# A change to a kernel

A Trainium2 kernel in raw Bass. Each change is traced through the code before it is run; then its result is given, and at the end why.

## The inputs

From the reference program:

~~~python
D_MODEL = 1024
BATCH = 1
SEQ = 256
DEPTH = 2
F32 = jnp.float32
CHUNK = 64
N_EVEN = (DEPTH + 1) // 2
N_ODD = DEPTH // 2
NORM_EPS = 1e-6
A_Q_HEADS = 8
A_KV_HEADS = 2
A_GROUP = A_Q_HEADS // A_KV_HEADS
A_HEAD_DIM = D_MODEL // 16
A_WINDOW = 128
A_WINDOW_CHUNKS = A_WINDOW // CHUNK
B_HEADS = 4
B_DK = D_MODEL // 8
B_DV = D_MODEL // 8
C_HEADS = 8
C_DK = D_MODEL // 16
C_DV = D_MODEL // 16
C_CONV = 4
D_HEADS = 4
D_DK = D_MODEL // 16
D_DV = D_MODEL // 8
ROPE_BASE = 10000.0
MOE_GROUPS = 4
MOE_EXPERTS_PER_GROUP = 8
MOE_TOP_K = 2
MOE_HIDDEN = D_MODEL // 8
EVEN_SPLITS = (A_Q_HEADS * A_HEAD_DIM, A_KV_HEADS * A_HEAD_DIM, A_KV_HEADS * A_HEAD_DIM,
               B_HEADS * B_DK, B_HEADS * B_DK, B_HEADS * B_DV, B_HEADS * B_DV)
EVEN_IN = sum(EVEN_SPLITS)
EVEN_MIX = A_Q_HEADS * A_HEAD_DIM + B_HEADS * B_DV
C_QKV = C_HEADS * (2 * C_DK + C_DV)
ODD_IN = sum(ODD_SPLITS)
ODD_MIX = C_HEADS * C_DV + D_HEADS * D_DV
~~~

The reference program's inputs, by name, type and shape:

~~~text
x: float32 [1, 256, 1024]
mix_norm: float32 [2, 1024]
moe_norm: float32 [2, 1024]
ev_w_in: float32 [1, 1024, 2816]
ev_w_out: float32 [1, 1024, 1024]
a_q_gain: float32 [1, 64]
a_k_gain: float32 [1, 64]
a_sinks: float32 [1, 8]
b_lb_logits: float32 [3, 512]
b_out_gain: float32 [1, 128]
od_w_in: float32 [1, 1024, 3600]
od_w_out: float32 [1, 1024, 1024]
c_conv_w: float32 [1, 4, 1536]
c_a_log: float32 [1, 8]
c_dt_bias: float32 [1, 8]
c_out_gain: float32 [1, 64]
d_out_gain: float32 [1, 4, 128]
d_out_bias: float32 [1, 4, 128]
moe_w_rg: float32 [2, 1024, 4]
moe_b_rg: float32 [2, 4]
moe_w_re: float32 [2, 1024, 32]
moe_b_re: float32 [2, 32]
moe_w_gate: float32 [2, 4, 8, 1024, 128]
moe_w_up: float32 [2, 4, 8, 1024, 128]
moe_w_down: float32 [2, 4, 8, 128, 1024]
~~~

## The kernel

This version passes the check below. Parts that the changes do not touch are left out, as marked.

~~~python
from contextlib import ExitStack
import numpy as np
import concourse.bass as bass
from concourse import mybir
F32 = mybir.dt.float32
F32R = mybir.dt.float32r
U8 = mybir.dt.uint8
ALU = mybir.AluOpType
ACT = mybir.ActivationFunctionType
AX = mybir.AxisListType.X
P = 128
T = 256
NT = T // P
D = 1024
KT = D // P
CH = 64
# ... lines 17 to 24 left out
C_ID, C_TRIU, C_SLOW, C_STRIU, C_ONES, C_NEG, C_IOTA = (i * P for i in range(7))
# ... lines 26 to 34 left out
LEVELS = (1, 2, 4, 8, 16, 32, 64)
# ... lines 36 to 42 left out
def constant_table():
    c = np.zeros((P, C_END), np.float32)
    s, t = np.arange(P)[:, None], np.arange(P)[None, :]
# ... lines 46 to 50 left out
    c[:, C_NEG:C_NEG + P] = np.where(s <= t, 0.0, NEG)
    c[:, C_IOTA:C_IOTA + P] = t
    tt = np.arange(T)[None, :]
    for h in range(4):
        log_gamma = np.log(1.0 - 2.0 ** (-5.0 - h))
        dec = np.where(tt >= s, np.exp(np.maximum(tt - s, 0) * log_gamma), 0.0) * 64.0 ** -0.5
        c[:, C_DEC + h * T:C_DEC + (h + 1) * T] = dec
    freq = (10000.0 ** (-np.arange(0, 64, 2, dtype=np.float32) / 64)).astype(np.float32)
    for i in range(NT):
        ang = (np.arange(P, dtype=np.float32)[:, None] + i * P) * freq[None, :]
        c[:, C_COS + 32 * i:C_COS + 32 * (i + 1)] = np.cos(ang)
        c[:, C_SIN + 32 * i:C_SIN + 32 * (i + 1)] = np.sin(ang)
    c[:, C_SEL] = np.arange(P) < 64
    c[:, C_SEL + 1] = np.arange(P) >= 64
    c[:, C_LOW8:C_LOW8 + 64] = (np.arange(8)[None, :] < np.arange(8)[:, None]).ravel()
    c[:, C_LOW4:C_LOW4 + 16] = (np.arange(4)[None, :] < np.arange(4)[:, None]).ravel()
    c[:, C_HEAD:C_HEAD + 512] = np.arange(512)[None, :] // 64 == np.arange(P)[:, None]
    c[:, C_BLK:C_BLK + 4] = np.arange(4)[None, :] == np.arange(P)[:, None] // CAP
# ... lines 69 to 76 stand in the diff
ODD_CHUNKS = [("feat", 0, 384), ("feat", 384, 384), ("feat", 768, 384), ("feat", 1152, 384),
              ("tok", 1920, 384), ("tok", 2304, 384), ("tok", 2688, 384), ("tok", 3072, 384),
              ("tok", 1536, 384), ("tok", 3456, 144)]
# ... lines 80 to 85 left out
def program(nc, x, mix_norm, moe_norm, ev_w_in, ev_w_out, a_q_gain, a_k_gain, a_sinks, b_lb_logits,
# ... lines 87 to 90 left out
    with ctx:
        base = (nc.sbuf_base + 31) // 32 * 32
        top = [base]
        def at(name, shape, off, dt=F32):
            return nc.alloc_sbuf_tensor_at(name, shape, dt, offset=off)
# ... lines 96 to 109 left out
        CT = sb("CT", [P, C_END])
        MK = sb("MK", [P, len(LEVELS), P], U8)
        MKC = sb("MKC", [P, 6, CH], U8)
# ... lines 113 to 119 left out
        gb = top[0]
        top[0] += D * 4
        DGR = at("DGR", [P, NT, P], gb)
# ... lines 123 to 127 left out
        ident = CT[:, C_ID:C_ID + P]
        def mask(level):
            return MK[:, level, :]
# ... lines 131 to 140 left out
        ht = m.at
        HTH = m.take("HTH", [P, KT, T], F32R)
        HTL = m.take("HTL", [P, KT, T], F32R)
# ... lines 144 to 150 stand in the diff
        TB = m.take("TB", [P, NT, 1024])
        TQ = m.take("TQ", [P, 4, T])
# ... lines 153 to 158 left out
        ML = m.take("ML", [P, 2, 4 * T])
        PTS = at("PTS", [P, NT, 8, P], mix + (2 * 768 + 2 * 1024 + 4 * T) * 4)
# ... lines 161 to 165 left out
        SQA = at("SQA", [P, NT, 640], hh)
        KD = at("KD", [P, NT, 2, 2, 64], hh + NT * 640 * 4)
        SB = at("SB", [P, NT, 8, P], hh)
        SQB = at("SQB", [P, NT, 4, P], gb)
        VS = ROWS[:, :]
        m = Map(mix, END)
        TM = m.take("TM", [P, NT, 2064])
        cb = m.at
        CB = m.take("CB", [P, 12, T + 4])
# ... lines 175 to 177 left out
        U = m.take("U", [P, NT, 8, 64])
        R1 = m.take("R1", [P, 8, 64])
# ... lines 180 to 191 stand in the diff
        QTD = at("QTD", [P, 4, T], ub)
        m = Map(ov, ov + 2 * UNITS * UNIT * 4)
        QRD = m.take("QRD", [P, NT, 8, 64])
        TMP = m.take("TMP", [P, NT, 8, 64])
        SQD = m.take("SQD", [P, NT, 512])
        ATD = m.take("ATD", [P, 4, 384])
        SPW = at("SPW", [P, 3 * D], gb)
        m = Map(ht + 8192, hh)
        PTR = m.take("PTR", [P, QUADS, T], F32R)
        HL = at("HL", [P, NT, D], hh, F32R)
        m = Map(mix, END)
# ... lines 203 to 217 left out
        PS = ctx.enter_context(nc.psum_tensor("PS", [P, 8, 512], F32))
        sems = {}
        cnt = {}
        def sem(name):
            if name not in sems:
                sems[name] = ctx.enter_context(nc.semaphore(name))
            return sems[name]
        def done(ins, name, n=1):
            ins.then_inc(sem(name), n)
            cnt[name] = cnt.get(name, 0) + n
            return cnt[name]
        def linker(eng, name):
            def link(ins, also=None):
                if also is not None:
                    eng.wait_ge(sem(also), done(ins, also))
                else:
                    eng.wait_ge(sem(name), done(ins, name))
# ... lines 235 to 282 left out
        D_PIECES = [(0, 2, 6), (1, 3, 7)]
        C_PIECES = [(2, 0, 0), (3, 1, 1)]
        def residual_ready(eng, n, tile=1):
# ... lines 286 to 288 left out
            else:
                eng.wait_ge(sem("proj_ev"), outs_before[layer, "out", 2] + 1 + tile)
# ... lines 291 to 309 left out
        def _(sp):
# ... lines 311 to 329 left out
            def chunks_in(l, what):
                w = (w_in if what == "in" else w_out)[l]
                for c, (_, c0, n) in enumerate(CHUNKS[l] if what == "in" else OUT_CHUNKS):
# ... lines 333 to 341 left out
                    src = w[0, :, c0:c0 + n].rearrange("(k p) n -> p k n", p=P)
                    if i == 0:
                        sp.dma_start(raw[:, 0:2], src[:, 0:2]).then_inc(sem("first"), 16)
                        raw, src = raw[:, 2:], src[:, 2:]
                    sp.dma_start(raw, src).then_inc(sem(f"landed{s}"), 16)
            def experts_in(l):
                def load(kind, q, j, m):
                    g, e = divmod(4 * q + j, E)
                    if m < 2:
                        src = (moe_w_gate, moe_w_up)[m][l, g, e].rearrange("(p k) f -> p (k f)", p=P)
                        sp.dma_start(gate_up_raw(q, j)[:, m * D:(m + 1) * D], src).then_inc(sem(f"{kind}{q % 2}"), 16)
# ... lines 353 to 450 left out
            for i in range(NT):
                for b in range(2):
# ... lines 453 to 456 left out
                    cs = slice(512 * b, 512 * b + 512)
                    sp.dma_start(ov_[:, i, cs], X[:, i, cs]).then_inc(sem("out"), 16)
# ... lines 459 to 491 left out
        def project(pe, layer, what, c):
            kind, _, w = (CHUNKS[layer] if what == "in" else OUT_CHUNKS)[c]
            n_out = NT if kind == "tok" else w // P
            if bank_free(layer, what, c, n_out):
                pe.wait_ge(sem("proj_ev"), bank_free(layer, what, c, n_out))
# ... lines 497 to 500 left out
        def project_unit(pe, layer, what, c, j):
# ... lines 502 to 510 left out
                for kk in range(2):
                    k = 2 * j + kk
                    for n in range(n_out):
# ... lines 514 to 518 left out
                        else:
                            cs = slice(n * P, (n + 1) * P)
# ... lines 521 to 551 left out
        def rsqrt(pool, link, name, out, ss, tmp, scale, n=1, rows=slice(0, P)):
# ... lines 553 to 558 left out
        proj_total = {0: outs_before[0, "out", 0], 1: outs_before[1, "out", 0]}
        N_PAR = 17
        @block.gpsimd
        def _(pool):
# ... lines 563 to 566 left out
            def param(dst, src):
                pool.dma_start(dst, src).then_inc(sem("par_in"), 16)
# ... lines 569 to 580 left out
            pool.dma_start(MKF[:, :, :], masks).then_inc(sem("mk_in"), 16)
# ... lines 582 to 594 left out
            n_par += param(RB[:, :, 0:G], moe_b_rg.rearrange("(o l) n -> o l n", o=1).to_broadcast([P, 2, G]))
            n_par += param(RB[:, :, G:], moe_b_re.rearrange("(o l) n -> o l n", o=1).to_broadcast([P, 2, G * E]))
            for l in range(2):
                pool.dma_start(RW[:, l, :, 0:G], moe_w_rg[l].rearrange("(k p) n -> p k n", p=P)).then_inc(sem("rw_in"), 16)
# ... lines 599 to 608 stand in the diff
            pool.wait_ge(sem("pt"), 2)
            for l in range(2):
# ... lines 611 to 614 left out
            for L in range(2, 9):
                if L == 6:
                    pool.wait_ge(sem("sumsq"), 1)
                    rsqrt(pool, link, "root", ARS, ASS, ASS, 1.0 / 64)
# ... lines 619 to 621 left out
                if L <= 6:
# ... lines 623 to 626 left out
                    ref = v[:, :, h - 1:h].to_broadcast([P, n, h])
                    done(nc.gpsimd.tensor_tensor(out=dv[:, :, h:], in0=v[:, :, h:], in1=ref, op=ALU.subtract), "b_d")
                    done(nc.gpsimd.tensor_tensor(out=dv[:, :, 0:h], in0=ref, in1=v[:, :, 0:h], op=ALU.subtract), "b_d")
                elif L == 7:
                    v, dv = (a.rearrange("p (n c) -> p n c", c=P) for a in (bf, d))
                    done(nc.gpsimd.tensor_copy(dv[:, :, CH:], v[:, :, CH:]), "b_d")
                    done(nc.gpsimd.tensor_tensor(out=dv[:, :, 0:CH], in0=v[:, :, CH - 1:CH].to_broadcast([P, 8, CH]),
                                                 in1=v[:, :, 0:CH], op=ALU.subtract), "b_d")
                else:
                    v, dv = LB[:, :, :], d.rearrange("p (h t) -> p h t", h=4)
                    sh = [P, 4, CH]
                    bl = BL01.unsqueeze(2)
                    link(nc.gpsimd.tensor_tensor(out=bl, in0=v[:, :, 63:64], in1=v[:, :, 127:128], op=ALU.add))
                    nc.gpsimd.tensor_copy(dv[:, :, 128:192], v[:, :, 128:192])
                    nc.gpsimd.tensor_tensor(out=dv[:, :, 192:256], in0=v[:, :, 192:256],
                                            in1=v[:, :, 191:192].to_broadcast(sh), op=ALU.add)
                    done(nc.gpsimd.tensor_tensor(out=dv[:, :, 64:128], in0=v[:, :, 127:128].to_broadcast(sh),
                                                 in1=v[:, :, 64:128], op=ALU.subtract), "b_d")
                    done(nc.gpsimd.tensor_tensor(out=dv[:, :, 0:64], in0=bl.to_broadcast(sh),
                                                 in1=v[:, :, 0:64], op=ALU.subtract), "b_d")
            for i in range(NT):
                pool.wait_ge(sem("sumsq"), 2 + i)
                b4 = slice(4 * i, 4 * i + 4)
                rsqrt(pool, link, "root", BRS[:, b4], BSS[:, b4], BSS[:, b4], 1.0 / 128)
# ... lines 651 to 659 left out
            pool.dma_start(DG[:, :], d_out_gain.rearrange("o h n -> o (h n)")[0].partition_broadcast(P)).then_inc(sem("dg_in"), 16)
            pool.dma_start(DB[:, :], d_out_bias.rearrange("o h n -> o (h n)")[0].partition_broadcast(P)).then_inc(sem("dg_in"), 16)
# ... lines 662 to 668 stand in the diff
            xr = TM[:, :, 528:1040].rearrange("p i (h n) -> p i h n", n=64)
            x1, x2 = xr[:, :, :, 0:32], xr[:, :, :, 32:64]
            cos, sin = (CT[:, c:c + 64].rearrange("p (i n) -> p i n", i=2).unsqueeze(2).to_broadcast([P, 2, 8, 32])
# ... lines 672 to 681 left out
            pool.wait_ge(sem("sumsq"), 4)
            link(nc.gpsimd.tensor_tensor(out=CRK, in0=CSS, in1=NH[:, 0:32], op=ALU.pow))
# ... lines 684 to 696 stand in the diff
                done(nc.gpsimd.tensor_tensor(out=COS_[:, c4], in0=COS_[:, c4], in1=NH[:, 0:4], op=ALU.pow), "root")
            if stop == 3:
# ... lines 699 to 701 left out
        def _(act):
            link = linker(act, "act_step")
            def norm(n):
                for i in range(NT):
                    if n == 0:
                        act.wait_ge(sem(f"x_in{i}"), 16)
                        done(nc.scalar.activation(H[:, i, :], X[:, i, :], ACT.Square, scale=1.0 / 32,
                                                  accum_out=MSQ[:, 2 * i:2 * i + 1]), "ms")
                        continue
                    for b in range(2):
                        act.wait_ge(sem("comb_x"), 4 * PARTS - 3 + 2 * i + b)
                        cs = slice(512 * b, 512 * b + 512)
                        done(nc.scalar.activation(H[:, i, cs], X[:, i, cs], ACT.Square, scale=1.0 / 32,
                                                  accum_out=MSQ[:, 2 * i + b:2 * i + b + 1]), "ms")
            def norm_hi(layer, kb):
                for k in (2 * kb, 2 * kb + 1):
                    act.wait_ge(sem("hT_ps"), 12 * layer + k + 1)
                    done(nc.scalar.activation(HTH[:, k, :], PS[:, NORM_BANK[k], 0:T], ACT.Copy,
                                              scale=GC[:, KT * layer + k:KT * layer + k + 1]), "hT_hi")
            def lhs_hi(n, pieces):
                for at, kb, bank in pieces:
                    act.wait_ge(sem("hT_ps"), 12 * (n // 2) + 8 + at + 1)
                    done(nc.scalar.activation(HTH[:, 2 * kb:2 * kb + 2, :], PS[:, bank, :].rearrange("p (k t) -> p k t", k=2),
                                              ACT.Copy), "hT_hi")
# ... lines 726 to 762 left out
            def out_split(layer, n):
                c, j = OUT_UNITS[layer][n]
                split_hi(act, slot_of[layer, "out", c], j)
            def router_input(l):
# ... lines 767 to 771 left out
                def squares(c):
                    _, c0, w = OUT_CHUNKS[c]
                    for i in range(NT):
                        act.wait_ge(sem("proj_ev"), outs_before[l, "out", c] + i + 1)
# ... lines 776 to 791 left out
            def moe(l):
# ... lines 793 to 795 left out
                def gathered(g):
                    w = T if g < G else SPILL
                    for u in range(5):
                        t = 5 * ((G + 1) * l + NTH[g]) + u
                        act.wait_ge(sem("g_ps"), t + 1)
                        src = PS[:, 6 + t % 2, :]
# ... lines 802 to 858 left out
            act.wait_ge(sem("pt"), done(nc.scalar.activation(GC, PS[:, 7, 0:2 * KT], ACT.Copy), "pt"))
# ... lines 860 to 871 left out
            def log_forget():
                act.wait_ge(sem("proj_ev"), outs_before[0, "in", 3])
# ... lines 874 to 880 left out
            def qk_squares():
                act.wait_ge(sem("proj_ev"), outs_before[0, "in", 5])
# ... lines 883 to 891 left out
            def swapped_values():
                act.wait_ge(sem("proj_ev"), outs_before[0, "in", 5])
# ... lines 894 to 903 left out
            def probs_T(i):
                act.wait_ge(sem("a_PT"), 2 * i + 2)
                b = (4, 2)[i]
                done(nc.scalar.activation(PTS[:, i, :, :], PS[:, b:b + 2, :].rearrange("p a (h t) -> p (a h) t", t=P), ACT.Copy),
                     "a_PTS")
            def own_state():
                act.wait_ge(sem("b_cp"), 7)
                act.wait_ge(sem("b_mm"), 8)
                done(nc.scalar.activation(AT[0:64, :, :, CH:].rearrange("p i h t -> p (i h) t"),
                                          PS[0:64, 7, :].rearrange("p (n t) -> p n t", n=8), ACT.Copy), "b_off")
            def first_state():
                act.wait_ge(sem("b_mm"), 9)
                done(nc.scalar.activation(AXB[:, :, :], PS[:, 6, :].rearrange("p (h t) -> p h t", h=4), ACT.Copy), "b_off")
            def squares(i):
                act.wait_ge(sem("b_O"), i + 1)
                done(nc.scalar.activation(SQB[:, i, :, :], PS[:, 7 - i, :].rearrange("p (h n) -> p h n", h=4), ACT.Square), "b_sq")
            def output_gate():
                act.wait_ge(sem("proj_ev"), proj_total[0])
# ... lines 922 to 926 left out
            evacuate(0, 2)
            split(3, 3)
# ... lines 929 to 935 stand in the diff
            split(5, 2, 3)
            b_exp(3)
# ... lines 938 to 985 left out
            def layer1_early(c):
                if 2 <= c < 6:
                    conv_tanh(c - 2)
                if c == 6:
# ... lines 990 to 994 left out
                    done(nc.scalar.activation(SQC[:, :, :], SL[:, 0:8, :], ACT.Square), "c_sqc")
# ... lines 996 to 1002 left out
            def layer1_middle(c, j):
                if (c, j) == (8, 1):
                    for b in range(2):
                        act.wait_ge(sem("d_T"), b + 1)
                        done(nc.scalar.activation(QTD[:, 2 * b:2 * b + 2, :], PS[:, 6 + b, :].rearrange("p (a t) -> p a t", a=2),
                                                  ACT.Copy), "d_QT")
            in_projection(1, len(CHUNKS[1]), layer1_early, layer1_middle)
            evacuate(1, len(CHUNKS[1]) - 1)
# ... lines 1011 to 1028 stand in the diff
                done(nc.scalar.activation(U[:, i, 4 * g:4 * g + 4, :],
                                          PS[:, 2 * i + g, o:o + 256].rearrange("p (h n) -> p h n", h=4), ACT.Copy), "c_Us")
            def squares(i, g, n):
# ... lines 1032 to 1056 stand in the diff
            solved(1, 0, 3)
            squares(1, 0, 2)
            out_split(1, 2)
            solved(1, 1, 4)
            squares(0, 1, 3)
            out_split(1, 3)
            squares(1, 1, 4)
            lhs_hi(3, C_PIECES[0:1])
            out_split(1, 4)
            out_split(1, 5)
            lhs_hi(3, C_PIECES[1:2])
            for n in range(6, 12):
                out_split(1, n)
# ... lines 1070 to 1074 left out
        def _(dve):
# ... lines 1076 to 1099 left out
            def lhs_lo(n, pieces):
                for at, kb, bank in pieces:
                    dve.wait_ge(sem("hT_hi"), 12 * (n // 2) + 8 + at + 1)
                    done(tt(HTL[:, 2 * kb:2 * kb + 2, :], PS[:, bank, :].rearrange("p (k t) -> p k t", k=2),
                            HTH[:, 2 * kb:2 * kb + 2, :].bitcast(F32), SUB), "hT_lo")
# ... lines 1105 to 1114 left out
            def out_split(layer, n):
                c, j = OUT_UNITS[layer][n]
                split_lo(dve, slot_of[layer, "out", c], j)
# ... lines 1118 to 1135 left out
            def moe(l):
# ... lines 1137 to 1241 left out
                def y_lo(t):
                    for b in range(2):
                        dve.wait_ge(sem("y_hi"), 2 * (PARTS * l + t) + b + 1)
                        cs = slice(512 * b, 512 * b + 512)
# ... lines 1246 to 1315 left out
            def keys_and_queries():
                dve.wait_ge(sem("proj_ev"), outs_before[0, "in", 3])
# ... lines 1318 to 1322 left out
            def first_factors():
                dve.wait_ge(sem("b_rst"), 1)
                m1 = odd(ML[:, 1, :])
# ... lines 1326 to 1340 left out
            def normed_keys():
                dve.wait_ge(sem("root"), 1)
# ... lines 1343 to 1377 left out
            def b_place(L):
# ... lines 1379 to 1382 left out
                m1 = mask(L - 1).rearrange("p (m c) -> p m c", c=c)[:, :, c // 2:]
# ... lines 1384 to 1389 left out
            def gated_rows(i):
                dve.wait_ge(sem("root"), 2 + i)
# ... lines 1392 to 1454 left out
            def conv(c):
                dve.wait_ge(sem("proj_ev"), outs_before[1, "in", c] + 3)
                for tap in range(4):
                    for b in range(3 * c, 3 * c + 3):
                        w = PT[:, tap * 12 + b:tap * 12 + b + 1]
                        src = CB[:, b, tap:tap + T]
# ... lines 1461 to 1477 left out
            def layer1_small(c):
                if c == 5:
                    dve.wait_ge(sem("proj_ev"), outs_before[1, "in", 5])
# ... lines 1481 to 1489 left out
                if c == 7:
# ... lines 1491 to 1499 left out
                    link(tt(BCOL[:, 0:16], PS[:, 6, 0:16], SPL, ADD), also="c_rb")
                    link(tt(BCOL[:, 16:24], PS[:, 6, 16:24], SPL[:, 0:8], SUB), also="c_rb")
                if c == 8:
                    dve.wait_ge(sem("c_row"), 1)
                    rows = [PS[:, 4 + 2 * i:6 + 2 * i, :].rearrange("p a (h t) -> p (a h) t", t=P) for i in range(2)]
                    tri = [GA[:, :, 0:P], GA[:, :, 2 * P:3 * P]]
                    for i in range(NT):
                        link(tt(tri[i], rows[i], bc(BCOL[:, 8 * i:8 * i + 8], 2, [P, 8, P]), SUB), also="c_ga")
                    done(tt(GA[:, :, P:2 * P], rows[1], bc(BCOL[:, 16:24], 2, [P, 8, P]), ADD), "c_ga")
# ... lines 1509 to 1511 left out
            def negated(g):
                dve.wait_ge(sem("c_kk"), g + 1)
                if g:
                    done(stt(NTD[:, 6:8, :], PS[:, 2:4, 0:384], -1.0, GA[:, 6:8, :], MUL, MUL), "c_nt")
# ... lines 1516 to 1537 stand in the diff
                hs = slice(2 * r, 2 * r + 2)
                done(tt(ATD[:, hs, 0:T], PS[:, 6:8, 0:T], dec[:, hs, :], MUL), "d_at")
                done(tt(ATD[:, hs, T:384], PS[:, 6:8, T:384], dec[:, hs, 0:P], MUL), "d_at")
            def query_scores(r):
                dve.wait_ge(sem("c_qkp"), r + 1)
                hs = slice(2 * r, 2 * r + 2)
                done(tt(GA[:, hs, :], PS[:, 6:8, 0:384], GA[:, hs, :], MUL), "c_at")
            def residue(g, n):
                dve.wait_ge(sem("c_R"), n)
                hs = slice(4 * g, 4 * g + 4)
                done(tt(R1[:, hs, :], PS[:, 2 + g, 0:256].rearrange("p (h n) -> p h n", h=4), VB[:, 1, hs, :], ADD), "c_R1")
# ... lines 1549 to 1553 left out
            def gated(i, g, n):
                dve.wait_ge(sem("root"), 5 + n)
                cs = slice(256 * g, 256 * g + 256)
                c4 = COS_[:, 8 * g + 4 * i:8 * g + 4 * i + 4]
                link(tt(sc[:, i, cs].rearrange("p (h n) -> p h n", n=64), out_ps(i, g).rearrange("p (h n) -> p h n", n=64),
                        bc(c4, 2, [P, 4, 64]), MUL))
                done(tt(TM[:, i, cs], sc[:, i, cs], SG[:, i, cs], MUL), "mix")
            o8 = PS[:, 6:8, :].rearrange("p i (h n) -> p (i h) n", n=P)
            xc8 = QRD[:, :, :, :].rearrange("p i h n -> p (i h n)").rearrange("p (a n) -> p a n", n=P)
            xc2 = QRD[:, :, :, :].rearrange("p i h n -> p i (h n)")
            tg = TMP[:, :, :, :].rearrange("p i h n -> p i (h n)")
            g16 = SG[:, :, :].rearrange("p i (h n) -> p (i h) n", n=64)
# ... lines 1566 to 1621 stand in the diff
            out_split(1, 2)
            gated(1, 0, 2)
            norm_sum(0, 1, 3)
            out_split(1, 3)
            lhs_lo(3, C_PIECES[0:1])
# ... lines 1627 to 1629 left out
            out_split(1, 4)
            out_split(1, 5)
            lhs_lo(3, C_PIECES[1:2])
            out_split(1, 6)
            out_split(1, 7)
            out_split(1, 8)
            out_split(1, 9)
            out_add(1, 0)
            out_split(1, 10)
            out_split(1, 11)
# ... lines 1640 to 1645 left out
        def _(pe):
            mm = nc.tensor.matmul
            def transposes(b, dst_src, name):
                for dst, src in dst_src:
# ... lines 1650 to 1705 left out
            def moe(l):
# ... lines 1707 to 1715 left out
                pe.wait_ge(sem("proj_ev"), outs_before[l, "out", 2] + NT)
# ... lines 1717 to 1855 left out
            def units(c, *js):
                for j in js:
                    if j == 0:
                        pe.wait_ge(sem("proj_ev"), bank_free(0, "in", c, NT))
# ... lines 1860 to 1896 left out
            def q_T(n):
                if n == 0:
                    pe.wait_ge(sem("b_cp"), 1)
                pe.wait_ge(sem("proj_ev"), outs_before[0, "in", 4 + n])
# ... lines 1901 to 1907 left out
            def scores(i):
                pe.wait_ge(sem("a_QT"), 3)
                if i:
                    pe.wait_ge(sem("proj_ev"), outs_before[0, "in", 7])
# ... lines 1912 to 1933 left out
            def attention_T():
                pe.wait_ge(sem("a_PTS"), 2)
                pe.wait_ge(sem("a_vs"), 2)
                pe.wait_ge(sem("proj_ev"), proj_total[0])
# ... lines 1938 to 1948 left out
            def recurrence_out(i):
                pe.wait_ge(sem("b_off"), 2)
                for h in range(4):
                    hs = slice(h * P, (h + 1) * P)
# ... lines 1953 to 1994 left out
            pe.wait_ge(sem("mix"), 2)
# ... lines 1996 to 2001 left out
            pe.wait_ge(sem("proj_ev"), outs_before[0, "out", 1])
            router_T(0, (0, 1, 2))
            out_units(0, (10, 11))
            pe.wait_ge(sem("proj_ev"), outs_before[0, "out", 2])
# ... lines 2006 to 2057 left out
            def retention_scores(r):
                if r:
                    pe.wait_ge(sem("d_at"), 2 * r)
                for h in (2 * r, 2 * r + 1):
                    rows = slice(64 * (h % 2), 64 * (h % 2) + 64)
                    k, q = QTD[rows, 2 + h // 2, :], QTD[rows, h // 2, :]
# ... lines 2064 to 2066 left out
            def retention_out():
                pe.wait_ge(sem("d_at"), 4)
                for i in range(NT):
                    for h in range(4):
                        hs, vs = slice(h * P, (h + 1) * P), slice(1040 + h * P, 1040 + (h + 1) * P)
                        last = mm(PS[:, 6 + i, hs], ATD[:, h, 256 * i:256 * i + P], TM[:, i, vs], start=True, stop=i == 0)
                        if i:
                            last = mm(PS[:, 6 + i, hs], ATD[:, h, P:2 * P], TM[:, 0, vs], start=False, stop=True)
                    done(last, "d_O")
            def values_T():
                pe.wait_ge(sem("d_xc"), 1)
                for i in range(NT):
                    for j in range(4):
                        last = nc.tensor.transpose(PS[:, 6 + i, j * P:(j + 1) * P], SL[:, 8 + j, i * P:(i + 1) * P], ident)
                done(last, "c_vt")
            def query_scores(r):
                if r == 0:
                    pe.wait_ge(sem("c_vb"), 2)
                else:
                    pe.wait_ge(sem("c_at"), r)
                for h in (2 * r, 2 * r + 1):
                    rows = slice(64 * (h % 2), 64 * (h % 2) + 64)
                    k, q = SL[rows, 4 + h // 2, :], SL[rows, h // 2, :]
                    mm(PS[:, 6 + h % 2, 0:T], k[:, 0:P], q, start=True, stop=True)
# ... lines 2091 to 2140 stand in the diff
                for h in range(4 * g, 4 * g + 4):
                    last = mm(PS[:, 2 + g, (h % 4) * 64:(h % 4) * 64 + 64], NTD[:, h, P:2 * P], U[:, 0, h, :], start=True, stop=True)
                done(last, "c_R")
            def second_rows(g):
                pe.wait_ge(sem("c_R1"), g + 1)
                solved(1, g, R1[:, :, :])
            def outputs(i, g, n):
                pe.wait_ge(sem("c_Us"), n)
                pe.wait_ge(sem("c_at"), 2 * g + 2)
                for h in range(4 * g, 4 * g + 4):
                    o = out_ps(i, g)[:, (h % 4) * 64:(h % 4) * 64 + 64]
                    last = mm(o, GA[:, h, P * i:P * i + P], U[:, 0, h, :], start=True, stop=i == 0)
                    if i:
                        last = mm(o, GA[:, h, 2 * P:], U[:, 1, h, :], start=False, stop=True)
                done(last, "c_O")
            def mixed(i, k):
                return TM[:, i, k * P:(k + 1) * P] if k < 4 else TM[:, i, 1552 + (k - 4) * P:1552 + (k - 3) * P]
# ... lines 2158 to 2187 stand in the diff
            outputs(0, 1, 2)
            second_rows(1)
            out_units(1, (1,))
            outputs(1, 1, 4)
            lhs(mixed, lambda i: pe.wait_ge(sem("mix"), 3 + i), C_PIECES[0:1])
            pe.wait_ge(sem("hT_lo"), 15)
            out_units(1, (2, 3, 4))
            lhs(mixed, lambda i: pe.wait_ge(sem("mix"), 5 + i), C_PIECES[1:2])
# ... lines 2196 to 2198 left out
            pe.wait_ge(sem("proj_ev"), outs_before[1, "out", 1])
            router_T(1, (0, 1, 2))
            out_units(1, (8, 9, 10, 11))
            pe.wait_ge(sem("proj_ev"), outs_before[1, "out", 2])
# ... lines 2203 to 2210 left out
def kernel(**inputs):
# ... lines 2212 to 2214 left out
    arrays = {name: np.ascontiguousarray(inputs[name]) for name in INPUTS}
# ... lines 2216 to 2222 left out
~~~

## The check

Each version is built for the chip and then run in the instruction-level simulator with its race detector on. The run must end, and the outputs must be finite and agree with the reference within bounds. A version can fail by a data race, a semaphore race, a deadlock, NaN or inf, wrong values, a read of memory that it has not written, or a refusal by the build. The simulator fills memory that was never written with NaN and refuses most reads of bytes that still belong to an earlier tile.

## Change 1, to the kernel above

~~~diff
--- before.py
+++ after.py
@@ -69,8 +69,10 @@
     return c
 def level_masks():
     s, t = np.arange(P)[:, None], np.arange(P)[None, :]
-    return np.stack([(s // (2 * h) == t // (2 * h)) & (s % (2 * h) < h) & (t % (2 * h) >= h)
-                     for h in LEVELS], 1).astype(np.float32)
+    upper = np.stack([(s // (2 * h) == t // (2 * h)) & (s % (2 * h) < h) & (t % (2 * h) >= h) for h in LEVELS], 1)
+    lower = np.stack([upper[0:CH, n, 0:CH].T for n in range(6)], 1)
+    lower = np.concatenate([lower, lower], 0).reshape(P, 3, P)
+    return np.concatenate([upper, lower], 1).astype(np.float32)
 EVEN_CHUNKS = [("feat", 768, 384), ("feat", 1152, 384), ("feat", 1536, 256),
                ("tok", 0, 384), ("tok", 384, 384),
                ("tok", 1792, 384), ("tok", 2176, 384), ("tok", 2560, 256)]
@@ -144,7 +146,7 @@
         hh = m.at
         H = m.take("H", [P, NT, D])
         mix = m.at
-        MKF = at("MKF", [P, len(LEVELS), P], mix)
+        MKF = at("MKF", [P, len(LEVELS) + 3, P], mix)
         m = Map(mix, END)
         TA = m.take("TA", [P, NT, 768])
         GR = at("GR", [P, P], m.at)
@@ -180,12 +182,12 @@
         DG = m.take("DG", [P, 512])
         DB = m.take("DB", [P, 512])
         SG = at("SG", [P, NT, 512], hh)
-        YS = at("YS", [P, NT, 8, 64], hh + 4096)
         GA = at("GA", [P, 8, 384], cb)
         SQC = at("SQC", [P, 8, T], cb)
-        XC = at("XC", [P, NT, 8, 64], ht)
-        QC = at("QC", [P, NT, 8, 64], ht + 8192)
-        YC = at("YC", [P, NT, 8, 64], gb)
+        UT = at("UT", [P, 3, 8, P], ht)
+        XC = at("XC", [P, 2, 384], ht + 4096)
+        QC = at("QC", [P, 2, 8, 64], ht + 12288)
+        YC = at("YC", [P, 8, NT, 64], gb)
         NTD = at("NTD", [P, 8, 384], base + NTD_SLOT * SLOT * 4)
         QRE = at("QRE", [P, NT, 8, 64], hh)
         TRE = at("TRE", [P, NT, 8, 64], hh + 4096)
@@ -599,10 +601,9 @@
                 pool.dma_start(RW[:, l, :, G:], moe_w_re[l].rearrange("(k p) n -> p k n", p=P)).then_inc(sem("rw_in"), 16)
             assert n_par == N_PAR
             pool.wait_ge(sem("mk_in"), 16)
-            link(nc.gpsimd.tensor_copy(MK[:, :, :], MKF[:, :, :]), also="mask")
-            for c in range(2):
-                rows = slice(CH * c, CH * c + CH)
-                link(nc.gpsimd.tensor_copy(MKC[rows, :, :], MKF[rows, 0:6, rows]), also="mask")
+            link(nc.gpsimd.tensor_copy(MK[:, :, :], MKF[:, 0:len(LEVELS), :]), also="mask")
+            link(nc.gpsimd.tensor_copy(MKC[:, :, :].rearrange("p l t -> p (l t)"),
+                                       MKF[:, len(LEVELS):, :].rearrange("p l t -> p (l t)")), also="mask")
             link(nc.gpsimd.memset(RST[:, :], 1.0))
             done(nc.gpsimd.memset(RST[:, :].rearrange("p (c t) -> p c t", t=CH)[:, :, 0:1], 0.0), "b_rst")
             pool.wait_ge(sem("rw_in"), 64)
@@ -662,7 +663,7 @@
             for c in range(2):
                 rows = slice(CH * c, CH * c + CH)
                 pool.wait_ge(sem("hT_ps"), 20)
-                link(nc.gpsimd.tensor_copy(YC[rows, :, :, :].rearrange("p i h t -> p (i h) t"),
+                link(nc.gpsimd.tensor_copy(YC[rows, :, :, :].rearrange("p h i t -> p (h i) t"),
                                            bc(ident[rows, rows], 1, [CH, 16, CH])), also="c_yi")
             pool.wait_ge(sem("hT_lo"), 12)
             pool.wait_ge(sem("proj_ev"), outs_before[1, "in", 6])
@@ -684,13 +685,13 @@
             pk = (a.rearrange("p (i n) -> p i n", i=2)[:, :, 8:16] for a in (CSS, CRK))
             done(nc.gpsimd.tensor_tensor(out=SVC.rearrange("p (i n) -> p i n", i=2), in0=next(pk), in1=next(pk), op=ALU.mult),
                  "root")
+            pool.wait_ge(sem("root"), 4)
+            pool.wait_ge(sem("proj_ev"), proj_total[1])
+            for i in range(NT):
+                link(nc.gpsimd.memset(UT[CH:P, 2 * i, :, 0:CH], 0.0), also="c_uz")
             pool.wait_ge(sem("sumsq"), 5)
             rsqrt(pool, link, "root", DRS, DSS, DSS, 1.0 / 128)
             pool.wait_ge(sem("root"), 5)
-            for g in range(2):
-                hs = slice(4 * g, 4 * g + 4)
-                pool.wait_ge(sem(f"c_Y{g}"), 5)
-                link(nc.gpsimd.tensor_copy(YS[CH:P, :, hs, :], YC[CH:P, :, hs, :]), also="c_ys")
             for n in range(4):
                 pool.wait_ge(sem("sumsq"), 6 + n)
                 c4 = slice(4 * n, 4 * n + 4)
@@ -929,7 +930,7 @@
             split(4, 0, 1)
             log_forget()
             split(4, 2, 3)
-            act.wait_ge(sem("mask"), 3)
+            act.wait_ge(sem("mask"), 2)
             evacuate(0, 3)
             split(5, 0, 1)
             b_exp(2)
@@ -1011,18 +1012,18 @@
             act.wait_ge(sem("proj_ev"), proj_total[1])
             chunk_done(act, 1, "in", len(CHUNKS[1]) - 1)
             act.wait_ge(sem("hT_lo"), 12)
-            def heads(a, g):
-                return a[:, :, 4 * g:4 * g + 4, :]
-            def level_ps(b, g):
-                return PS[:, b + g, :].rearrange("p (i h t) -> p i h t", i=2, h=4)
             def inverse_X(g, L):
-                rows = slice(0, P if L < 6 else CH)
                 act.wait_ge(sem(f"c_T{g}"), L)
-                done(nc.scalar.activation(heads(XC, g)[rows], level_ps(0, g)[rows], ACT.Copy), f"c_X{g}")
-            def inverse_Q(g, L):
-                rows = slice(0 if L < 6 else CH, P)
-                act.wait_ge(sem(f"c_Q{g}"), L)
-                done(nc.scalar.activation(heads(QC, g)[rows], level_ps(2, g)[rows], ACT.Copy), f"c_Qs{g}")
+                done(nc.scalar.activation(XC[:, g, :], PS[:, g, 0:384], ACT.Copy), f"c_X{g}")
+            def inverse_last_Q(g):
+                act.wait_ge(sem(f"c_Q{g}"), 1)
+                done(nc.scalar.activation(QC[CH:P, g, :, :], PS[CH:P, 2 + g, :].rearrange("p (n t) -> p n t", n=8), ACT.Copy),
+                     f"c_Qs{g}")
+            def inverse_upper(g, c):
+                act.wait_ge(sem(f"c_T{g}"), 6)
+                rows = slice(CH * c, CH * c + CH)
+                done(nc.scalar.activation(UT[rows, 0::2, 4 * g:4 * g + 4, rows],
+                                          PS[rows, g, :].rearrange("p (h i t) -> p i h t", h=4, i=2), ACT.Copy), f"c_Qs{g}")
             def solved(i, g, n):
                 act.wait_ge(sem("c_U"), n)
                 o = 256 * i
@@ -1032,25 +1033,31 @@
                 act.wait_ge(sem("c_O"), n)
                 done(nc.scalar.activation(sc[:, i, 256 * g:256 * g + 256], out_ps(i, g), ACT.Square), "c_osq")
             inverse_X(0, 1)
+            inverse_X(0, 2)
             inverse_X(1, 1)
-            inverse_Q(0, 1)
-            inverse_Q(1, 1)
             done(nc.scalar.activation(SG[:, :, :], TM[:, :, 0:512], ACT.Tanh, scale=0.5), "gate_t")
             done(nc.scalar.activation(TMP[:, :, :, :].rearrange("p i h n -> p i (h n)"), TM[:, :, 1552:2064], ACT.Tanh,
                                       scale=0.5), "gate_t")
-            for L in range(2, 7):
-                inverse_X(0, L)
-                inverse_X(1, L)
-                inverse_Q(0, L)
-                inverse_Q(1, L)
-                if L == 2:
-                    act.wait_ge(sem("d_xc"), 1)
-                    done(nc.scalar.activation(SQD[:, :, :], QRD[:, :, :, :].rearrange("p i h n -> p i (h n)"), ACT.Square), "d_sq")
+            inverse_X(0, 3)
+            inverse_X(1, 2)
+            act.wait_ge(sem("d_xc"), 1)
+            done(nc.scalar.activation(SQD[:, :, :], QRD[:, :, :, :].rearrange("p i h n -> p i (h n)"), ACT.Square), "d_sq")
+            inverse_X(0, 4)
+            inverse_X(1, 3)
+            inverse_X(0, 5)
+            inverse_X(1, 4)
+            inverse_last_Q(0)
+            inverse_upper(0, 1)
+            inverse_X(1, 5)
+            inverse_upper(0, 0)
+            inverse_last_Q(1)
+            inverse_upper(1, 1)
+            solved(0, 0, 1)
+            inverse_upper(1, 0)
+            solved(0, 1, 2)
             act.wait_ge(sem("d_mix"), 1)
             act.wait_ge(sem("d_O"), 2)
             out_split(1, 0)
-            solved(0, 0, 1)
-            solved(0, 1, 2)
             lhs_hi(3, D_PIECES)
             out_split(1, 1)
             squares(0, 0, 1)
@@ -1516,22 +1523,30 @@
                     done(stt(NTD[:, 4:6, :], PS[:, 4:6, 0:384], -1.0, GA[:, 4:6, :], MUL, MUL), "c_nt")
                 else:
                     done(stt(NTD[:, 0:4, :], PS[:, 4:8, 0:384], -1.0, GA[:, 0:4, :], MUL, MUL), "c_nt")
-                dve.wait_ge(sem("c_nt"), 2 * g + 1)
-                hs = slice(4 * g, 4 * g + 4)
-                for c in range(2):
-                    rows = slice(CH * c, CH * c + CH)
-                    src = NTD[rows, hs, :].rearrange("p h (a t) -> p h a t", t=CH)[:, :, c::4, :]
-                    done(nc.vector.copy_predicated(YC[rows, :, hs, :].rearrange("p i h t -> p h i t"),
-                                                   MKC[rows, 0, :].unsqueeze(1).unsqueeze(1).to_broadcast([CH, 4, 2, CH]), src), "c_ones")
+            def placed(g, L, b):
+                c = 2 ** (L + 1)
+                for half in range(2):
+                    cols = slice(32 * half, 32 * half + 32)
+                    to = YC[:, 4 * g:4 * g + 4, :, cols].rearrange("p h i (m c) -> p (h i) m c", c=c)[:, :, :, 0:c // 2]
+                    m1 = MKC[:, L, cols].rearrange("p (m c) -> p m c", c=c)[:, :, 0:c // 2]
+                    z = PS[:, b, 0:128].rearrange("p (n m c) -> p n m c", n=8, c=c // 2)
+                    done(nc.vector.copy_predicated(to, m1.unsqueeze(1).to_broadcast([P, 8, 32 // c, c // 2]), z), f"c_Y{g}")
+            def first_level(g):
+                dve.wait_ge(sem(f"c_N{g}"), 1)
+                placed(g, 0, g)
             def inverse_level(g, L):
                 dve.wait_ge(sem(f"c_Z{g}"), L)
-                z = PS[:, 4 + g, :].rearrange("p (i h t) -> p i h t", i=2, h=4)
                 hs = slice(4 * g, 4 * g + 4)
-                if L < 6:
-                    done(nc.vector.copy_predicated(YC[:, :, hs, :],
-                                                   MKC[:, L, :].unsqueeze(1).unsqueeze(1).to_broadcast([P, 2, 4, CH]), z), f"c_Y{g}")
+                if L < 5:
+                    placed(g, L, 2 + 2 * g)
+                elif L == 5:
+                    m1 = MKC[:, L, 0:32].unsqueeze(1).to_broadcast([P, 4, 32])
+                    for i in range(NT):
+                        z = PS[:, 2 + 2 * g + i, 0:128].rearrange("p (h c) -> p h c", h=4)
+                        done(nc.vector.copy_predicated(YC[:, hs, i, 0:32], m1, z), f"c_Y{g}")
                 else:
-                    done(nc.vector.tensor_copy(YS[0:CH, :, hs, :], z[0:CH]), f"c_Y{g}")
+                    z = PS[0:CH, 4 + g, :].rearrange("p (h i t) -> p i h t", h=4, i=2)
+                    done(nc.vector.tensor_copy(UT[0:CH, 0::2, hs, CH:P], z), "c_ys")
             dec = CT[:, C_DEC:C_DEC + 4 * T].rearrange("p (h t) -> p h t", h=4)
             def retention_scores(r):
                 dve.wait_ge(sem("d_S"), r + 1)
@@ -1566,56 +1581,58 @@
             dve.wait_ge(sem("c_gexp"), 1)
             dve.wait_ge(sem("unit_lo"), slot_units[slot_of[1, "in", len(CHUNKS[1]) - 1]])
             dve.wait_ge(sem("c_yi"), 2)
-            dve.wait_ge(sem("mask"), 3)
+            dve.wait_ge(sem("mask"), 2)
             negated(0)
             dve.wait_ge(sem("proj_ev"), proj_total[1])
             chunk_done(dve, 1, "in", len(CHUNKS[1]) - 1)
             retention_scores(0)
+            first_level(0)
             negated(1)
             retention_scores(1)
             inverse_level(0, 1)
+            first_level(1)
+            inverse_level(0, 2)
             inverse_level(1, 1)
             dve.wait_ge(sem("d_O"), 2)
             link(total(DMU, o8))
             link(ts(DMU, DMU, 1.0 / P, MUL))
             done(tt(xc8, o8, bc(DMU, 2, [P, 8, P]), SUB), "d_xc")
-            inverse_level(0, 2)
+            inverse_level(0, 3)
             inverse_level(1, 2)
             dve.wait_ge(sem("root"), 4)
             dve.wait_ge(sem("c_vt"), 1)
             for i in range(NT):
                 done(tt(VB[:, i, :, :], PS[:, 6 + i, :].rearrange("p (h n) -> p h n", h=8),
                         bc(SVC[:, 8 * i:8 * i + 8], 2, [P, 8, 64]), MUL), "c_vb")
+            inverse_level(0, 4)
+            inverse_level(1, 3)
             dve.wait_ge(sem("d_sq"), 1)
             done(total(DSS, SQD[:, :, :].rearrange("p i (h n) -> p (i h) n", n=P)), "sumsq")
-            inverse_level(0, 3)
-            inverse_level(1, 3)
             query_scores(0)
+            inverse_level(0, 5)
+            inverse_level(1, 4)
+            query_scores(1)
             dve.wait_ge(sem("root"), 5)
             link(tt(xc8, xc8, bc(DRS, 2, [P, 8, P]), MUL))
+            inverse_level(0, 6)
+            inverse_level(1, 5)
+            query_scores(2)
             dve.wait_ge(sem("dg_in"), 32)
             link(tt(xc2, xc2, bc(DG[:, :], 1, [P, 2, 512]), MUL))
-            inverse_level(0, 4)
-            inverse_level(1, 4)
-            query_scores(1)
+            inverse_level(1, 6)
+            query_scores(3)
             link(tt(xc2, xc2, bc(DB[:, :], 1, [P, 2, 512]), ADD))
+            residue(0, 1)
             dve.wait_ge(sem("gate_t"), 2)
             link(stt(tg, tg, 1.0, TM[:, :, 1552:2064], ADD, MUL))
-            inverse_level(0, 5)
-            inverse_level(1, 5)
             done(stt(TM[:, :, 1552:2064], xc2, 0.5, tg, MUL, MUL), "d_mix")
-            query_scores(2)
+            residue(1, 2)
+            out_split(1, 0)
+            lhs_lo(3, D_PIECES)
             dve.wait_ge(sem("gate_t"), 1)
             link(stt(SG[:, :, :], SG[:, :, :], 1.0, TM[:, :, 0:512], ADD, MUL))
-            inverse_level(0, 6)
-            inverse_level(1, 6)
-            query_scores(3)
             link(stt(g16, g16, 0.5, bc(CGAIN, 1, [P, 16, 64]), MUL, MUL))
-            out_split(1, 0)
-            lhs_lo(3, D_PIECES)
-            residue(0, 1)
             out_split(1, 1)
-            residue(1, 2)
             norm_sum(0, 0, 1)
             norm_sum(1, 0, 2)
             gated(0, 0, 1)
@@ -2091,50 +2108,83 @@
                     last = mm(PS[:, 6 + h % 2, T:384], k[:, P:T], q[:, P:T], start=True, stop=True)
                 done(last, "c_qkp")
             low, high = halves = [slice(0, CH), slice(CH, P)]
-            def where(b, i, h):
-                return b + h // 4, slice(256 * i + CH * (h % 4), 256 * i + CH * (h % 4) + CH)
             def group(g):
-                return [(i, h) for i in range(NT) for h in range(4 * g, 4 * g + 4)]
-            def inverse_T(g, L):
-                if L == 1:
-                    pe.wait_ge(sem("c_ones"), 2 * g + 2)
+                return [(i, h) for h in range(4 * g, 4 * g + 4) for i in range(NT)]
+            quarters = [slice(32 * q, 32 * q + 32) for q in range(4)]
+            def first_half(a, L):
+                return a.rearrange("p (m c) -> p m c", c=2 ** (L + 1))[:, :, 0:2 ** L]
+            def key_block(q, i, h):
+                return NTD[quarters[q], h, 256 * i + 32 * q:256 * i + 32 * q + 32]
+            def inverse_block(q, i, h):
+                return YC[quarters[q], h, i, 32 * (q % 2):32 * (q % 2) + 32]
+            def inverse_N(g):
+                pe.wait_ge(sem("c_nt"), 2 * g + 1)
+                for n, (i, h) in enumerate(group(g)):
+                    for q, rows in enumerate(quarters):
+                        last = mm(PS[rows, g, 16 * n:16 * n + 16], key_block(q, i, h), first_half(ident[rows, rows], 0),
+                                  start=True, stop=True)
+                done(last, f"c_N{g}")
+            def strip(c, i):
+                return slice(CH * c + 32 * i, CH * c + 32 * i + 32)
+            def inverse_TQ(g, L):
+                pe.wait_ge(sem(f"c_Y{g}"), 2 * L)
+                if L < 5:
+                    for n, (i, h) in enumerate(group(g)):
+                        for q, rows in enumerate(quarters):
+                            mm(PS[rows, g, 32 * n:32 * n + 32], inverse_block(q, i, h), ident[rows, rows], start=True, stop=True)
+                    for n, (i, h) in enumerate(group(g)):
+                        o = 256 + 16 * n
+                        for q, rows in enumerate(quarters):
+                            last = mm(PS[rows, g, o:o + 16], key_block(q, i, h), first_half(inverse_block(q, i, h), L),
+                                      start=True, stop=True)
                 else:
-                    pe.wait_ge(sem(f"c_Y{g}"), L - 1)
-                for i, h in group(g):
-                    b, cs = where(0, i, h)
-                    for rows in halves if L < 6 else (low,):
-                        last = mm(PS[rows, b, cs], YC[rows, i, h, :], ident[rows, rows], start=True, stop=True)
+                    for i, h in group(g):
+                        o = CH * (h % 4)
+                        for c, rows in enumerate(halves):
+                            mm(PS[strip(c, i), g, o:o + CH], YC[rows, h, i, 32:64], ident[rows, rows], start=True, stop=True)
+                    for i, h in group(g):
+                        o = 256 + 32 * (h % 4)
+                        for c, rows in enumerate(halves):
+                            b = 256 * i + CH * c + 32
+                            last = mm(PS[strip(c, i), g, o:o + 32], NTD[rows, h, b:b + 32], YC[rows, h, i, 0:32], start=True, stop=True)
                 done(last, f"c_T{g}")
-            def inverse_Q(g, L):
+            def inverse_Z(g, L):
                 pe.wait_ge(sem(f"c_X{g}"), L)
-                for i, h in group(g):
-                    b, cs = where(2, i, h)
-                    if L < 6:
+                for n, (i, h) in enumerate(group(g)):
+                    if L < 5:
+                        for q, rows in enumerate(quarters):
+                            last = mm(PS[rows, 2 + 2 * g, 16 * n:16 * n + 16], XC[rows, g, 32 * n:32 * n + 32],
+                                      XC[rows, g, 256 + 16 * n:256 + 16 * n + 16], start=True, stop=True)
+                    else:
+                        o = h % 4
                         for c, rows in enumerate(halves):
-                            last = mm(PS[rows, b, cs], NTD[rows, h, 256 * i + CH * c:256 * i + CH * c + CH], XC[rows, i, h, :],
-                                      start=True, stop=True)
-                    else:
-                        last = mm(PS[high, b, cs], NTD[low, h, 256 * i + CH:256 * i + P], XC[low, i, h, :], start=True, stop=True)
+                            last = mm(PS[rows, 2 + 2 * g + i, 32 * o:32 * o + 32], XC[strip(c, i), g, CH * o:CH * o + CH],
+                                      XC[strip(c, i), g, 256 + 32 * o:256 + 32 * o + 32], start=True, stop=True)
+                done(last, f"c_Z{g}")
+            def inverse_last(g):
+                pe.wait_ge(sem(f"c_Y{g}"), 12)
+                for n, (i, h) in enumerate(group(g)):
+                    last = mm(PS[high, 2 + g, CH * n:CH * n + CH], NTD[low, h, 256 * i + CH:256 * i + P], YC[low, h, i, :],
+                              start=True, stop=True)
                 done(last, f"c_Q{g}")
-            def inverse_Z(g, L):
-                pe.wait_ge(sem(f"c_Qs{g}"), L)
-                for i, h in group(g):
-                    b, cs = where(4, i, h)
-                    if L < 6:
-                        for rows in halves:
-                            last = mm(PS[rows, b, cs], QC[rows, i, h, :], YC[rows, i, h, :], start=True, stop=True)
-                    else:
-                        last = mm(PS[low, b, cs], QC[high, i, h, :], YC[high, i, h, :], start=True, stop=True)
+                for n, (i, h) in enumerate(group(g)):
+                    for rows in halves:
+                        last = mm(PS[rows, g, CH * n:CH * n + CH], YC[rows, h, i, :], ident[rows, rows], start=True, stop=True)
+                done(last, f"c_T{g}")
+            def inverse_last_Z(g):
+                pe.wait_ge(sem(f"c_Qs{g}"), 2)
+                for n, (i, h) in enumerate(group(g)):
+                    last = mm(PS[low, 4 + g, CH * n:CH * n + CH], QC[high, g, n, :], UT[high, 2 * i, h, CH:P], start=True, stop=True)
                 done(last, f"c_Z{g}")
             def solved(i, g, rhs):
                 for h in range(4 * g, 4 * g + 4):
                     hs = slice(256 * i + (h % 4) * 64, 256 * i + (h % 4) * 64 + 64)
-                    mm(PS[low, 2 * i + g, hs], YC[low, i, h, :], rhs[low, h, :], start=True, stop=True)
-                    last = mm(PS[high, 2 * i + g, hs], YS[:, i, h, :], rhs[:, h, :], start=True, stop=True)
+                    last = mm(PS[:, 2 * i + g, hs], UT[:, 2 * i, h, :], rhs[:, h, :], start=True, stop=True)
                 done(last, "c_U")
             def first_rows(g):
+                pe.wait_ge(sem("c_uz"), 2)
                 pe.wait_ge(sem("c_ys"), g + 1)
-                pe.wait_ge(sem(f"c_Y{g}"), 6)
+                pe.wait_ge(sem(f"c_Qs{g}"), 3)
                 solved(0, g, VB[:, 0, :, :])
             def residue(g, n):
                 pe.wait_ge(sem("c_Us"), n)
@@ -2158,30 +2208,49 @@
             pe.wait_ge(sem("c_nt"), 1)
             retention_scores(0)
             pe.wait_ge(sem("proj_ev"), proj_total[1])
+            inverse_N(0)
             key_scores(1)
+            inverse_TQ(0, 1)
             retention_scores(1)
-            pe.wait_ge(sem("c_nt"), 3)
-            for L in range(1, 7):
-                inverse_T(0, L)
-                inverse_T(1, L)
-                inverse_Q(0, L)
-                inverse_Q(1, L)
-                if L == 1:
-                    retention_out()
-                inverse_Z(0, L)
-                inverse_Z(1, L)
-                if L == 2:
-                    values_T()
-                if L >= 3:
-                    query_scores(L - 3)
+            pe.wait_ge(sem("c_nt"), 2)
+            inverse_Z(0, 1)
+            inverse_N(1)
+            inverse_TQ(0, 2)
+            inverse_TQ(1, 1)
+            retention_out()
+            inverse_Z(0, 2)
+            inverse_Z(1, 1)
+            inverse_TQ(0, 3)
+            inverse_TQ(1, 2)
+            inverse_Z(0, 3)
+            inverse_Z(1, 2)
+            values_T()
+            inverse_TQ(0, 4)
+            inverse_TQ(1, 3)
+            inverse_Z(0, 4)
+            inverse_Z(1, 3)
+            query_scores(0)
+            inverse_TQ(0, 5)
+            inverse_TQ(1, 4)
+            inverse_Z(0, 5)
+            inverse_Z(1, 4)
+            query_scores(1)
+            inverse_last(0)
+            inverse_TQ(1, 5)
+            inverse_last_Z(0)
+            inverse_Z(1, 5)
+            query_scores(2)
+            inverse_last(1)
             first_rows(0)
+            query_scores(3)
+            inverse_last_Z(1)
+            residue(0, 1)
             first_rows(1)
             pe.wait_ge(sem("c_at"), 4)
+            outputs(0, 0, 1)
+            second_rows(0)
+            residue(1, 2)
             lhs(mixed, lambda i: pe.wait_ge(sem("d_mix"), 1), D_PIECES)
-            residue(0, 1)
-            outputs(0, 0, 1)
-            residue(1, 2)
-            second_rows(0)
             outputs(1, 0, 3)
             pe.wait_ge(sem("hT_lo"), 14)
             out_units(1, (0,))
~~~

### Trace

**Step 1. Hunks in order.**
- `level_masks` returns 10 planes; three pack six transposed 64-wide masks.
- `MKF` grows from 7 to 10 planes (3584 to 5120 bytes) at `mix`.
- `YS` goes; `UT` is new at `ht`; `XC` and `YC` get new shapes and places, `QC` a new place.
- Pool: `MKC` becomes one copy, so `mask` ends at 2; `YC` is initialised as (h i).
- Pool: memsets of `UT` with `c_uz`; the `c_ys` copies leave Pool.
- ACT: `inverse_X`, `inverse_last_Q`, `inverse_upper` and a new order.
- DVE: `placed`, `first_level`, `inverse_level` and a new order.
- PE: `inverse_N`, `inverse_TQ`, `inverse_Z`, `inverse_last`, `inverse_last_Z`, `solved` and a new order.

**Step 2. Masks.** `upper[0:CH, n, 0:CH].T` stacked gives [64,6,64]; doubled it is [128,6,64], which is 384 values per row and reshapes to (128,3,128). The flat copy into `MKC` [P,6,64] has matching counts. Pool links twice with `also="mask"`, so 2 is the total, and both printed waits read `sem("mask"), 2`. `MKF` at 5120 bytes stays inside `TA` (2·768·4 = 6144), and ACT waits for mask 2 before `evacuate(0, 3)`, the first "tok" chunk. The declaration of the `masks` DRAM tensor is among lines left out.

**Step 3. Layout at `ht`.** `UT` is 3·8·128·4 = 12288 bytes: plane 0 at 0, plane 1 at 4096, plane 2 at 8192. `XC` takes 4096 to 7168, inside plane 1, which `0::2` and `2 * i` never touch. `QC` takes 12288 to 16384, ending at `hh`. Does the later `lhs` overwrite live data? `D_PIECES` has kb 2 and 3, so `HTH` from 4096 (`XC`) and `HTL` from 12288 (`QC`). PE issues `lhs` after every reader of these, and the PSUM page states that matmuls complete in program order, so `hT_ps` covers them. `C_PIECES` covers planes 0 and 2, after `second_rows(1)`. Closed.

**Step 4. UT bytes.** `solved` reads `UT[:, 2 * i, h, :]` whole. High rows, left columns: memset, `c_uz` 2. Both diagonal blocks: `inverse_upper`, `c_Qs` 2 and 3. Low rows, right columns: DVE at level 6, `c_ys`. `first_rows` waits on `c_uz` 2, `c_ys` g+1 and `c_Qs` 3. All four blocks are covered. The memsets wait on `proj_total[1]`, after the projections that read `HTH`/`HTL`.

**Step 5. Algebra.** `inverse_N` forms `key_block`ᵀ times the even identity columns: the lower block's first-half columns, 16 per (h,i), 128 in all. `placed(g, 0, g)` reads `PS[:, b, 0:128]` as 8 by m by c/2, over two halves with the mask columns of each half. At L=4, c=32 gives m=1 and 16 columns. The last merge gives (Y22·N21·Y11)ᵀ, from `QC` as lhsT and `UT[high, …, CH:P]` as rhs, which belongs in the upper right. This agrees with lhsT=`UT` in `solved`.

**Step 6. Semaphore counts.** `c_Y` rises by 2 per level: levels 0 to 4 give 10, level 5 gives 12. `inverse_TQ` waits for 2L: 2 at L=1, 6 at L=3, 10 at L=5. `inverse_last` waits for 12. `c_Z` reaches 5 by `inverse_Z` and 6 by `inverse_last_Z`. `c_nt`: `negated(0)` gives 1, banks 2–3 read gives 2, banks 4–5 read gives 3. `inverse_Z(0, 1)` writes bank 2 behind `c_nt` 2; `inverse_N(1)` waits for 3, ahead of bank 4's first use. All counts are met.

**Step 7. Row tiles.** In `inverse_Z` at L=5 the operands sit at `strip(c, i)`; i=0 and i=1 are different row tiles writing the same 64 partitions. Could they meet in one bank and quadrant, which the Trainium skill's PSUM page calls a collision? `2 + 2 * g + i` separates them. The quarter matmuls use row tile q into quadrant q, so quadrants differ. Closed, but this makes g=1 use banks 4 and 5.

**Step 8. Who else uses banks 4 and 5?** `inverse_last_Z(g)` writes `PS[low, 4 + g, CH * n:CH * n + CH]`, n from 0 to 7. For g=0 that is bank 4, partitions 0–63, columns 0–511. The reader is DVE's `inverse_level(0, 6)`: `z = PS[0:CH, 4 + g, :]`, the same bytes.

PE's order is:
- `inverse_last(0)`
- `inverse_TQ(1, 5)`
- `inverse_last_Z(0)`
- `inverse_Z(1, 5)`

The last writes, for i=0, `PS[rows, 4, 32 * o:32 * o + 32]`, o from 0 to 3: bank 4, both halves, columns 0–127. This lands on the n=0 and n=1 results (head 0, both tiles).

**Step 9. Does anything hold `inverse_Z(1, 5)` until DVE has read?** Its only wait is `c_X1` at 5, from ACT's `inverse_X(1, 5)`, which waits for `c_T1` 5, from `inverse_TQ(1, 5)`. That PE block waits for `c_Y1` at 10, from `inverse_level(1, 4)`. On DVE the order is `inverse_level(0, 5)`, `inverse_level(1, 4)`, `query_scores(1)`, the `root` wait and `xc8` multiply, then `inverse_level(0, 6)`. So 10 is reached before the read. ACT runs `inverse_last_Q(0)` and `inverse_upper(0, 1)` before `inverse_X(1, 5)`; neither waits for that read. `c_ys` is awaited only in `first_rows`, later on PE. No edge runs from the DVE read to `inverse_Z(1, 5)`.

In the other direction, the read waits for `c_Z0` at 6, incremented by `inverse_last_Z(0)`, the block just before the overwriting matmuls. Thus the PE write and the DVE read of bank 4, partitions 0–63, columns 0–127 are unordered; where they overlap, it is also an engine collision on one bank and quadrant. With the overwrite first, `UT` would take finite wrong data.

**Step 10. Remaining banks.** `inverse_last_Z(1)` uses bank 5, after `inverse_last(1)` waited for `c_Y1` 12, so level 5's read of that bank is over. `inverse_last(1)` writes bank 3, last read by `inverse_level(0, 5)`; `inverse_last(0)` already waited for `c_Y0` 12. `first_rows(0)` writes bank 0 after `c_Qs0` 3. These are ordered.

**Step 11. Deadlock.** `inverse_level(0, 6)` precedes `inverse_level(1, 5)` on DVE; PE issues `inverse_last_Z(0)` before `inverse_Z(1, 5)`, so that matches. `retention_out` needs `d_at` 4, which DVE produces before `first_level(1)`. ACT's `d_xc` wait follows `inverse_X(1, 2)`, whose inputs need only `inverse_level(1, 1)`. No cycle is found.

**Step 12. Forecast.** The one fault found is bank 4: `inverse_Z(1, 5)` against `inverse_level(0, 6)`, unordered on every schedule. A race detector should report it before output values are compared; wrong values would be the second form. The unseen masks declaration is a smaller risk.

Verdict before the run: it fails with a data race (chance of passing: 4 in 100).

### Result

The version failed with a data race.

~~~text
PsumBankConflict: PSUM bank conflict (core 0): DVE READ(PS) and the earlier PE WRITE(PS) both use PSUM bank 4, partitions 0-31, and nothing orders them: the earlier instruction is PE instruction #3086 and engine DVE is only synchronized with PE instructions through #3073.
Prior Instruction I-6536 :  PE Matmult out=[dt.float32@PS_set+2144:[[4096, 64], [1, 32]]] in=[dt.float32@XC_100_set+736:[[768, 32], [1, 32]], dt.float32@XC_100_set+576:[[768, 32], [1, 64]]] start_tensor_calc=True stop_tensor_calc=True tile_size=(32, 64) tile_position=(0, 0) 
Current Instruction I-2570 : DVE TensorCopy wait:S[c_Z0]>=6 out=[dt.float32@UT_99_set+64:[[3072, 64], [2048, 2], [128, 4], [1, 64]]] in=[dt.float32@PS_set+2048:[[4096, 64], [64, 2], [128, 4], [1, 64]]]  update:S[c_ys]++1
  F
~~~

## Trying a fix

Steps 8 and 9 found this. I-6536 is the `inverse_Z(1, 5)` write (2144 = 2048 + 96: bank 4, `o` 3); I-2570 is `inverse_level(0, 6)`, waiting `c_Z0` 6. The message's tail is cut. A disjoint bank suffices: `2 + g`'s low half is already drained, without another wait.

~~~diff
--- before.py
+++ after.py
@@ -1546,5 +1546,5 @@
                         done(nc.vector.copy_predicated(YC[:, hs, i, 0:32], m1, z), f"c_Y{g}")
                 else:
-                    z = PS[0:CH, 4 + g, :].rearrange("p (h i t) -> p i h t", h=4, i=2)
+                    z = PS[0:CH, 2 + g, :].rearrange("p (h i t) -> p i h t", h=4, i=2)
                     done(nc.vector.tensor_copy(UT[0:CH, 0::2, hs, CH:P], z), "c_ys")
             dec = CT[:, C_DEC:C_DEC + 4 * T].rearrange("p (h t) -> p h t", h=4)
@@ -2175,5 +2175,5 @@
                 pe.wait_ge(sem(f"c_Qs{g}"), 2)
                 for n, (i, h) in enumerate(group(g)):
-                    last = mm(PS[low, 4 + g, CH * n:CH * n + CH], QC[high, g, n, :], UT[high, 2 * i, h, CH:P], start=True, stop=True)
+                    last = mm(PS[low, 2 + g, CH * n:CH * n + CH], QC[high, g, n, :], UT[high, 2 * i, h, CH:P], start=True, stop=True)
                 done(last, f"c_Z{g}")
             def solved(i, g, rhs):
~~~

`inverse_last(0)` waits for `c_Y0` 12, so banks 2 and 3 are drained of level 5 before reuse. `c_Qs` 2 orders ACT's read of the high half. `residue` rewrites these banks only after `c_ys`, through `first_rows`, `c_U` and `c_Us`. No count or space changes. The remaining risk is a later hidden fault, perhaps in left-out lines such as `out_ps`; passing is likely. Chance of passing: 85 in 100.

The patched version passed the check.

The run confirms that the patched version passes; it was not run on a chip. The patch cures the fault by giving the last product a drained bank, with no wait added and no part of the change given up. The two edits belong together. Group 1's last product now takes the low half of bank 3, which group 0 used at level 5. This is safe because `inverse_last(0)` waits for `c_Y0` 12.

## Why change 1 failed

The deciding rule is the Trainium skill's PSUM page: two engines may not use one bank and quadrant at once, so a TensorE write there and another engine's read must be ordered. Here the write must come second, because it replaces bytes that the read needs. Before the change, `where(4, i, h)` gave group 0 bank 4 and group 1 bank 5 at every level.

The fault could show on a chip: overlapping accesses raise `PSUM_COLLISION`, and an early overwrite puts wrong data into `UT` (not run).

The trace in hindsight. Steps 8 and 9 decided it, and the message confirms them. 

Step 1: that `YC` gets a new place is false. It stays at `gb`, and only the order of its axes changes.

Step 11: "whose inputs need only `inverse_level(1, 1)`" is too narrow, because it leaves out queue order. PE runs `inverse_TQ(0, 3)` ahead of `inverse_TQ(1, 2)`, so `c_T1` 2 also needs `c_Y0` 6 from `inverse_level(0, 2)`. That precedes `inverse_level(1, 1)` on DVE, so no cycle follows.

Step 2 left the masks declaration open. The patched version passes without touching it, which settles that doubt and the deadlock question for the simulator. No second fault showed.

To carry over. When two groups are staggered through shared PSUM banks, list the banks and quadrants of every level for both groups, including a last level that takes another bank than the levels before it. For each reuse, find the wait, or the chain of waits, that puts the earlier read before the new write.
